# Start-up section reordered: adaLN loads chunk by chunk, token-major weight load and its hi/lo split in two halves, root schedule moved earlier

A Trainium2 kernel in raw Bass, reviewed for correctness before it was run.

## The reference

~~~python
import jax, jax.numpy as jnp
from jax import lax
import numpy as np
D_MODEL = 1024
BATCH = 1
SEQ = 1024
DEPTH = 1
HEAD_DIM = 64
Q_BLOCK = 128
CONV_WIDTH = 3
CONV_CH = 256
DSA_HEADS = 4
IDX_HEADS = 4
IDX_DIM = 64
DSA_TOPK_MAX = 256
FOX_HEADS = 4
SWA_HEADS = 4
SWA_KV_HEADS = 2
WINDOW = 128
N_BRANCH = 4
BRANCH_WIDTH = 256
D_FF = -(-8 * D_MODEL // (3 * 256)) * 256
RMS_EPS = 1e-6
N_MOD = 6
IN_SIZES = (
    CONV_CH, CONV_CH, CONV_CH,
    DSA_HEADS * HEAD_DIM, HEAD_DIM, HEAD_DIM,
    IDX_HEADS * IDX_DIM, IDX_DIM, IDX_HEADS,
    FOX_HEADS * HEAD_DIM, FOX_HEADS * HEAD_DIM, FOX_HEADS * HEAD_DIM, FOX_HEADS,
    SWA_HEADS * HEAD_DIM, SWA_KV_HEADS * HEAD_DIM, SWA_KV_HEADS * HEAD_DIM,
    N_BRANCH * D_MODEL,
)
IN_WIDTH = sum(IN_SIZES)
kernel_name = "hybrid_gated_parallel_mixers"
def _split(z, sizes):
    offs = [int(o) for o in np.cumsum(sizes)[:-1]]
    return jnp.split(z, offs, axis=-1)
def _alibi_slopes(n):
    return jnp.asarray(2.0 ** (-8.0 * np.arange(1, n + 1) / n), dtype=jnp.float32)
def _rmsnorm(x, g):
    xf = x.astype(jnp.float32)
    y = xf * lax.rsqrt(jnp.mean(xf * xf, axis=-1, keepdims=True) + RMS_EPS)
    return (y * g.astype(jnp.float32)).astype(x.dtype)
def _to_blocks(a, bsz, nb):
    return jnp.moveaxis(a.reshape(bsz, nb, Q_BLOCK, *a.shape[2:]), 1, 0)
def _short_conv(u, b_gate, c_gate, w_conv):
    z = c_gate * u
    kern = w_conv[:, None, :].astype(z.dtype)
    y = lax.conv_general_dilated(z, kern, window_strides=(1,), padding=[(CONV_WIDTH - 1, 0)],
                                 dimension_numbers=('NWC', 'WIO', 'NWC'),
                                 feature_group_count=z.shape[-1])
    return b_gate * y
def _dsa(q, k, v, qi, ki, wi, slopes):
    bsz, L = q.shape[:2]
    nb = L // Q_BLOCK
    topk = min(DSA_TOPK_MAX, L // 4)
    scale = HEAD_DIM ** -0.5
    key_pos = jnp.arange(L)
    def blk(args):
        qb, qib, wib, t0 = args
        qpos = t0 + jnp.arange(Q_BLOCK)
        s = jnp.einsum('bqhd,bkd->bqhk', qib, ki).astype(jnp.float32)
        score = jnp.einsum('bqh,bqhk->bqk', wib.astype(jnp.float32), jax.nn.relu(s))
        causal = key_pos[None, :] <= qpos[:, None]
        score = jnp.where(causal[None], score, -jnp.inf)
        _, idx = lax.top_k(score, topk)
        kg = jax.vmap(lambda kb, ib: kb[ib])(k, idx)
        vg = jax.vmap(lambda vb, ib: vb[ib])(v, idx)
        dist = qpos[None, :, None] - idx
        logits = jnp.einsum('bqhd,bqkd->bhqk', qb, kg).astype(jnp.float32) * scale
        logits = logits - slopes[None, :, None, None] * dist[:, None].astype(jnp.float32)
        logits = jnp.where((dist >= 0)[:, None], logits, -jnp.inf)
        p = jax.nn.softmax(logits, axis=-1).astype(vg.dtype)
        return jnp.einsum('bhqk,bqkd->bqhd', p, vg)
    out = lax.map(blk, (_to_blocks(q, bsz, nb), _to_blocks(qi, bsz, nb), _to_blocks(wi, bsz, nb),
                        jnp.arange(nb) * Q_BLOCK))
    return jnp.moveaxis(out, 0, 1).reshape(bsz, L, DSA_HEADS * HEAD_DIM)
def _fox(q, k, v, f_logit):
    bsz, L = q.shape[:2]
    nb = L // Q_BLOCK
    scale = HEAD_DIM ** -0.5
    F = jnp.cumsum(jax.nn.log_sigmoid(f_logit.astype(jnp.float32)), axis=1)
    Ft = jnp.moveaxis(F, 1, 2)
    Fq_blocks = jnp.moveaxis(Ft.reshape(bsz, FOX_HEADS, nb, Q_BLOCK), 2, 0)
    key_pos = jnp.arange(L)
    def blk(args):
        qb, Fq, t0 = args
        qpos = t0 + jnp.arange(Q_BLOCK)
        logits = (jnp.einsum('bqhd,bkhd->bhqk', qb, k).astype(jnp.float32) * scale
                  + Fq[..., None] - Ft[:, :, None, :])
        causal = key_pos[None, :] <= qpos[:, None]
        logits = jnp.where(causal, logits, -jnp.inf)
        p = jax.nn.softmax(logits, axis=-1).astype(v.dtype)
        return jnp.einsum('bhqk,bkhd->bqhd', p, v)
    out = lax.map(blk, (_to_blocks(q, bsz, nb), Fq_blocks, jnp.arange(nb) * Q_BLOCK))
    return jnp.moveaxis(out, 0, 1).reshape(bsz, L, FOX_HEADS * HEAD_DIM)
def _swa(q, k, v, sinks, slopes):
    bsz, L = q.shape[:2]
    nb = L // Q_BLOCK
    G = SWA_HEADS // SWA_KV_HEADS
    scale = HEAD_DIM ** -0.5
    qb = q.reshape(bsz, nb, Q_BLOCK, SWA_KV_HEADS, G, HEAD_DIM)
    def band(a):
        a = a.reshape(bsz, nb, Q_BLOCK, SWA_KV_HEADS, HEAD_DIM)
        prev = jnp.pad(a[:, :-1], ((0, 0), (1, 0), (0, 0), (0, 0), (0, 0)))
        return jnp.concatenate([prev, a], axis=2)
    kb, vb = band(k), band(v)
    logits = jnp.einsum('bnqhgd,bnshd->bnhgqs', qb, kb).astype(jnp.float32) * scale
    i = jnp.arange(Q_BLOCK)[:, None]
    j = jnp.arange(2 * Q_BLOCK)[None, :]
    dist = i - j + Q_BLOCK
    key_ok = (jnp.arange(nb)[:, None, None] * Q_BLOCK + j[None] - Q_BLOCK) >= 0
    valid = (dist >= 0)[None] & (dist < WINDOW)[None] & key_ok
    sl = slopes.reshape(SWA_KV_HEADS, G)
    logits = logits - sl[None, None, :, :, None, None] * dist.astype(jnp.float32)
    logits = jnp.where(valid[None, :, None, None], logits, -jnp.inf)
    sink = jnp.broadcast_to(sinks.astype(jnp.float32).reshape(SWA_KV_HEADS, G)[None, None, :, :, None, None],
                            logits.shape[:-1] + (1,))
    p = jax.nn.softmax(jnp.concatenate([logits, sink], axis=-1), axis=-1)[..., :-1].astype(vb.dtype)
    out = jnp.einsum('bnhgqs,bnshd->bnqhgd', p, vb)
    return out.reshape(bsz, L, SWA_HEADS * HEAD_DIM)
def _mixer(h, w_in, conv_w, fox_bias, swa_sinks, w_branch, w_o, swa_slopes, dsa_slopes):
    bsz, L, _ = h.shape
    z = h @ w_in
    (a_u, a_b, a_c, d_q, d_k, d_v, d_qi, d_ki, d_wi,
     f_q, f_k, f_v, f_f, s_q, s_k, s_v, g) = _split(z, IN_SIZES)
    heads = lambda t, n, dh: t.reshape(bsz, L, n, dh)
    y_a = _short_conv(a_u, a_b, a_c, conv_w)
    y_d = _dsa(heads(d_q, DSA_HEADS, HEAD_DIM), d_k, d_v, heads(d_qi, IDX_HEADS, IDX_DIM),
               d_ki, d_wi, dsa_slopes)
    y_f = _fox(heads(f_q, FOX_HEADS, HEAD_DIM), heads(f_k, FOX_HEADS, HEAD_DIM),
               heads(f_v, FOX_HEADS, HEAD_DIM), f_f + fox_bias)
    y_s = _swa(heads(s_q, SWA_HEADS, HEAD_DIM), heads(s_k, SWA_KV_HEADS, HEAD_DIM),
               heads(s_v, SWA_KV_HEADS, HEAD_DIM), swa_sinks, swa_slopes)
    ys = jnp.stack([y_a, y_d, y_f, y_s], axis=2)
    proj = jnp.einsum('blnc,ncd->blnd', ys, w_branch)
    gates = jax.nn.sigmoid(g.reshape(bsz, L, N_BRANCH, D_MODEL))
    return jnp.sum(gates * proj, axis=2) @ w_o
def setup_inputs(seed: int = 0) -> dict:
    key = jax.random.key(seed)
    ks = jax.random.split(key, 16)
    nrm = lambda k, shape, s: jax.random.normal(k, shape, jnp.float32) * s
    return {
        "x": nrm(ks[0], (BATCH, SEQ, D_MODEL), 1.0),
        "c": nrm(ks[1], (BATCH, D_MODEL), 1.0),
        "w_ada": nrm(ks[2], (DEPTH, D_MODEL, N_MOD * D_MODEL), 0.5 * D_MODEL ** -0.5),
        "b_ada": nrm(ks[3], (DEPTH, N_MOD * D_MODEL), 0.02),
        "norm_g": 1.0 + nrm(ks[4], (DEPTH, 4, D_MODEL), 0.05),
        "w_in": nrm(ks[5], (DEPTH, D_MODEL, IN_WIDTH), D_MODEL ** -0.5),
        "conv_w": nrm(ks[6], (DEPTH, CONV_WIDTH, CONV_CH), CONV_WIDTH ** -0.5),
        "fox_bias": 2.0 + nrm(ks[7], (DEPTH, FOX_HEADS), 0.5),
        "swa_sinks": nrm(ks[8], (DEPTH, SWA_HEADS), 0.5),
        "w_branch": nrm(ks[9], (DEPTH, N_BRANCH, BRANCH_WIDTH, D_MODEL), BRANCH_WIDTH ** -0.5),
        "w_o": nrm(ks[10], (DEPTH, D_MODEL, D_MODEL), D_MODEL ** -0.5),
        "w_gate": nrm(ks[11], (DEPTH, D_MODEL, D_FF), D_MODEL ** -0.5),
        "w_up": nrm(ks[12], (DEPTH, D_MODEL, D_FF), D_MODEL ** -0.5),
        "w_down": nrm(ks[13], (DEPTH, D_FF, D_MODEL), D_FF ** -0.5),
    }
def reference(x, c, w_ada, b_ada, norm_g, w_in, conv_w, fox_bias, swa_sinks, w_branch, w_o,
              w_gate, w_up, w_down):
    slopes = _alibi_slopes(SWA_HEADS + DSA_HEADS)
    swa_slopes, dsa_slopes = slopes[:SWA_HEADS], slopes[SWA_HEADS:]
    for l in range(DEPTH):
        mod = jax.nn.silu(c) @ w_ada[l] + b_ada[l]
        sh1, sc1, g1, sh2, sc2, g2 = [m[:, None, :] for m in jnp.split(mod, N_MOD, axis=-1)]
        h = _rmsnorm(x, norm_g[l, 0]) * (1.0 + sc1) + sh1
        y = _mixer(h, w_in[l], conv_w[l], fox_bias[l], swa_sinks[l], w_branch[l], w_o[l],
                   swa_slopes, dsa_slopes)
        x = x + g1 * _rmsnorm(y, norm_g[l, 1])
        h = _rmsnorm(x, norm_g[l, 2]) * (1.0 + sc2) + sh2
        y = (jax.nn.silu(h @ w_gate[l]) * (h @ w_up[l])) @ w_down[l]
        x = x + g2 * _rmsnorm(y, norm_g[l, 3])
    return x
_drawn_inputs = setup_inputs
def setup_inputs(seed=0):
    import zlib
    import numpy as np
    out = dict(_drawn_inputs(seed))
    spreads = {}
    factors = {'fox_bias': 2.905, 'swa_sinks': 8.0}
    for name, (base, spread) in spreads.items():
        noise = np.random.default_rng([zlib.crc32(name.encode()), seed]).standard_normal(out[name].shape)
        drawn = base * np.exp(spread * noise) if base else spread * noise
        out[name] = __import__('jax').numpy.asarray(drawn.astype(out[name].dtype))
    for name, factor in factors.items():
        out[name] = (out[name] * factor).astype(out[name].dtype)
    return out
~~~

## The kernel before

This version passed the check below.

Parts that the change does not touch are left out, as marked.

~~~python
from contextlib import ExitStack, contextmanager
import concourse.bass as bass
from concourse import mybir
F32 = mybir.dt.float32
F32R = mybir.dt.float32r
BF16 = mybir.dt.bfloat16
ALU = mybir.AluOpType
ACT = mybir.ActivationFunctionType
P = 128
D = 1024
L = 1024
KT = D // P
TT = L // P
HALF = 512
HD = 64
HEADS = 4
BW = 256
BT = BW // P
FF = -(-8 * D // (3 * 256)) * 256
FT = FF // P
FG = FT // 2
TOPK = min(256, L // 4)
KB0 = TOPK // P
WINDOW = 128
EPS = 1e-6
BIG = 1e30
TAKEN = -3e38
VD, VF, VS, VWI, VFF = 0, 64, 320, 448, 452
VN = 456
T_IDX, T_CONV, T_FOX, T_SWA, T_AFS = 0, 3, 9, 13, 16
T_DSA = T_AFS + 3 * KT
T_GD = T_DSA + 3
T_WO = T_GD + KT
T_FFN = T_WO + KT
GT = (KT + BT) * P
FFN_AT = (0, 1, 3, 5)
FFN_AHEAD = ((1,), (2, 3), (4, 5), (6,))
U_FOX, U_SWA, U_DSA = 0, HEADS * TT, HEADS * TT + TT
O_FOX, O_SWA, O_DSA = 0, 2 * TT, 3 * TT
# ... lines 40 to 59 left out
def build(nc, x, w_z, w_v, w_gates, w_o, w_ffn, w_ada, cols, rows, per_head, consts, window_bias, distance, out):
    with ExitStack() as ctx:
        def sb(name, shape, dt=F32):
            return ctx.enter_context(nc.sbuf_tensor(name, shape, dt))
        def sem(name):
            return ctx.enter_context(nc.semaphore(name))
# ... lines 66 to 92 left out
        ps = ctx.enter_context(nc.psum_tensor("ps", [P, 8, HALF], F32))
        mix_dram = nc.dram_tensor("mix_dram", (P, KT, L), F32, kind="Internal").ap()
# ... lines 95 to 99 left out
        h_hi, h_lo = h_t[:, 0], h_t[:, 1]
        xs = region_a[:, :].rearrange("p (t n) -> p t n", t=8)
        z = xs
        lg = [xs[:, 4], xs[:, 5]]
        pt = [xs[:, 6], xs[:, 7]]
        spare = xs[:, 3]
        conv_z = region_a[:, 4 * L:4 * L + L + 2]
        vn = region_b[:, 0:TT * VN].rearrange("p (t n) -> p t n", t=TT)
        sc_at, at = {}, TT * VN
        for b in range(KB0, TT):
            sc_at[b] = region_b[:, at:at + (b + 1) * P]
            at += (b + 1) * P
        y_tok = [region_b[:, at:at + BW], diag[:, :, :].rearrange("p a n -> p (a n)")]
        raw_v = region_b[:, TT * VN:TT * VN + KT * VN]
        ada_raw = [region_b[:, i * D:(i + 1) * D] for i in range(3)]
        ada_sum2 = region_b[:, TT * VN:TT * VN + 4 * D].rearrange("p (c n) -> p c n", c=4)
        x1 = region_b[:, :].rearrange("p (t n) -> p t n", t=8)
        ada_sum1 = region_c[:, :].rearrange("p (c n) -> p c n", c=2)
        forget = ada_sum1
        y_s = region_c[:, :].rearrange("p (c n) -> p c n", c=BT)
        g_row = [region_c[:, 0:L], region_c[:, L:2 * L]]
        h_tmp = region_d[:, :]
        sig = region_d[:, 0:HALF]
        prj = region_d[:, HALF:L]
        act2 = [sig, prj]
        def y_hi(buf):
            return y_t[:, buf, 0]
        def y_lo(buf):
            return y_t[:, buf, 1]
        vw = y_t[:, :, :, :, :].rearrange("p a b c n -> p (a b c n)")
        vw_hi = vw[:, 0:KT * VN].rearrange("p (k n) -> p k n", k=KT)
        vw_lo = vw[:, 4 * L:4 * L + KT * VN].rearrange("p (k n) -> p k n", k=KT)
        s_pack = sem("s_pack")
        s_rows = sem("s_rows")
        s_xt = [sem(f"s_xt{t}") for t in range(TT)]
        s_x = sem("s_x")
        s_ada = [sem(f"s_ada{i}") for i in range(3)]
        s_ada_used = sem("s_ada_used")
        s_raw = [sem("s_raw0"), sem("s_raw1")]
        s_rawv = sem("s_rawv")
        s_w_hi = sem("s_w_hi")
        s_w_lo = sem("s_w_lo")
        s_vw_hi = sem("s_vw_hi")
        s_vw_lo = sem("s_vw_lo")
        s_silu = sem("s_silu")
        s_mod = sem("s_mod")
        s_root = sem("s_root")
        s_norm = sem("s_norm")
        s_ht = sem("s_ht")
        s_hval = sem("s_hval")
        pool_order = sem("pool_order")
        s_h_hi = sem("s_h_hi")
        s_h = sem("s_h")
# ... lines 153 to 216 left out
        def group_turned(u, y):
            kind, b, h = units[u]
            src = group_bank(u)[:, BW:2 * BW].rearrange("p (c n) -> p c n", c=BT)
            q = slice(b * P, (b + 1) * P)
            if kind == "fox":
                return y[:, h // 2, q], src[:, 0]
# ... lines 223 to 228 left out
        def z_dest(T, half):
            c = slice(half * HALF, (half + 1) * HALF)
            if T < T_CONV:
                return z[:, T, c], 1.0
# ... lines 233 to 237 left out
            elif T < T_AFS:
                j = T - T_SWA
            elif T < T_GD:
                j = T - T_DSA
            else:
                return z[:, T - T_WO, c], 1.0
            return z[:, j, c], HD ** -0.5 if j < 2 else 1.0
        def w_slot(T):
            return T % 2
        def gate_tiles(T):
            return T_AFS <= T < T_DSA or T_GD <= T < T_WO
        def width(T):
            return GT if gate_tiles(T) else D
        branch_buf = {"A": 0, "F": 1, "S": 0, "D": 1}
        afs = [("A", T_AFS), ("F", T_AFS + KT), ("S", T_AFS + 2 * KT)]
        block = ctx.enter_context(nc.Block())
        @block.sync
        def _(sp):
            sp.dma_start(col_pack[:, :], cols).then_inc(s_pack, 16)
            sp.dma_start(head_pack[:, :], per_head).then_inc(s_pack, 16)
            sp.dma_start(const[:, :, :], consts).then_inc(s_pack, 16)
            sp.dma_start(raw_v, w_v).then_inc(s_rawv, 16)
            def ada_load(n, chunk, k):
                if n >= 3:
                    sp.wait_ge(s_ada_used, n - 2)
                sp.dma_start(ada_raw[n % 3], w_ada[chunk, k]).then_inc(s_ada[n % 3], 16)
            def tile_load(T, src, i=0, step=0):
                if T >= 2:
                    sp.wait_ge(s_w_lo, T - 1 + i * step)
                sp.dma_start(raw[:, T % 2, 0:src.shape[-1]], src).then_inc(s_raw[T % 2], 16)
            def x_load(t):
                sp.dma_start(xs[:, t], x[t * P:(t + 1) * P, :]).then_inc(s_xt[t], 16)
            x_load(0)
            x_load(1)
            for k in range(KT):
                for chunk in range(2):
                    ada_load(2 * k + chunk, chunk, k)
            for t in range(2, TT):
                x_load(t)
            for T in range(T_AFS):
                tile_load(T, w_z[T])
                if T == T_CONV:
                    sp.wait_ge(s_h, 2 * TT)
                    sp.dma_start(region_d[:, :], window_bias).then_inc(s_table, 16)
            with sp.Fori(0, 3 * KT // 2) as i:
                for j in range(2):
                    tile_load(T_AFS + j, w_gates[i * 2 + j], i, 2)
            tile_load(T_DSA, w_z[T_AFS])
            tile_load(T_DSA + 1, w_z[T_AFS + 1])
            for dt in range(KT):
                sp.wait_ge(s_mix, MIX0 + 2 * (2 * KT + dt + 1))
                sp.dma_start(mix_dram[:, dt, :], z[:, dt]).then_inc(s_spill, 16)
            sp.dma_start(region_d[:, :], distance).then_inc(s_table, 16)
            tile_load(T_DSA + 2, w_z[T_AFS + 2])
            for j in range(2):
                tile_load(T_GD + j, w_gates[3 * KT + j])
            sp.wait_ge(s_of, O_DSA + TT)
            sp.wait_ge(s_spill, 16 * KT)
            for dt in range(KT):
                sp.dma_start(z[:, dt], mix_dram[:, dt, :]).then_inc(s_refill, 16)
            for k in range(KT):
                for j in range(4):
                    ada_load(2 * KT + 4 * k + j, 2 + j, k)
                T = T_GD + 2 + k
                tile_load(T, w_gates[3 * KT + T - T_GD] if T < T_WO else w_o[T - T_WO])
            sp.wait_ge(s_ada_used, 6 * KT)
            for j in range(2):
                sp.dma_start(ada_raw[1 + j], rows[j:j + 1, :].partition_broadcast(P)).then_inc(s_rows, 16)
                sp.dma_start(g_row[j], rows[2 + j:3 + j, :].partition_broadcast(P)).then_inc(s_rows, 16)
            for dt in range(2, 4):
                tile_load(T_WO + dt, w_o[dt])
            sp.wait_ge(s_mod, 4)
            for t in range(TT):
                sp.dma_start(x1[:, t], x[t * P:(t + 1) * P, :]).then_inc(s_x, 16)
            for dt in range(4, KT):
                tile_load(T_WO + dt, w_o[dt])
            with sp.Fori(0, FG) as i:
                for j in range(6):
                    tile_load(T_FFN + j, w_ffn[i * 6 + j], i, 6)
            for t in range(TT):
                sp.wait_ge(s_final, t + 1)
                sp.dma_start(out[t * P:(t + 1) * P, :], x1[:, t]).then_inc(s_out, 16)
            sp.wait_ge(s_out, 16 * TT)
        @block.tensor
        def _(pe):
# ... lines 323 to 326 left out
            def tile_half(o, slot, half, k0=0, n=KT, m_hi=h_hi, m_lo=h_lo):
                for k in range(n):
                    w = slice((k0 + k) * P, (k0 + k + 1) * P)
                    c = slice(half * HALF, (half + 1) * HALF)
                    mm = product(o, w_t[:, slot, 0, w], w_t[:, slot, 1, w], m_hi[:, k, c], m_lo[:, k, c],
                                 k == 0, k == n - 1)
                return mm
            def turn_x(t):
                pe.wait_ge(s_norm, t + 1)
                if t >= 2:
                    pe.wait_ge(s_hval, 2 * (t - 1))
                for k in range(KT):
                    mm = pe.transpose(ps[:, 2 * (t % 2) + k // 4, (k % 4) * P:(k % 4 + 1) * P],
                                      xs[:, t, k * P:(k + 1) * P], ident)
                mm.then_inc(s_ht, 1)
            def norm_x1(t):
                pe.wait_ge(s_norm, TT + t + 1)
                pe.wait_ge(s_hval, 2 * (TT + t - 1))
                for k in range(KT):
                    mm = pe.matmul(ps[:, 2 * (t % 2) + k // 4, (k % 4) * P:(k % 4 + 1) * P],
                                   x1[:, t, k * P:(k + 1) * P], diag[:, t % 2, :], start=True, stop=True)
                mm.then_inc(s_ht, 1)
            pe.wait_ge(s_pack, 48)
            for t in range(2):
                turn_x(t)
            pe.wait_ge(s_ada_used, 2 * KT)
            for c in range(2):
                for k in range(KT):
                    mm = pe.matmul(ps[:, 5, c * KT + k:c * KT + k + 1], ada_sum1[:, c, k * P:(k + 1) * P],
                                   ones[:, 0:1], start=True, stop=True)
            mm.then_inc(s_mod, 1)
            def token_major(t):
                pe.wait_ge(s_h, 2 * (t + 1))
                if t >= 2:
                    pe.wait_ge(s_vn, t - 1)
                c = slice(t * P, (t + 1) * P)
                for k in range(KT):
                    mm = product(ps[:, 4 + t % 2, 0:VN], h_hi[:, k, c], h_lo[:, k, c], vw_hi[:, k, :],
                                 vw_lo[:, k, :], k == 0, k == KT - 1)
                mm.then_inc(s_v, 1)
            pe.wait_ge(s_vw_lo, 1)
            pe.wait_ge(s_mod, 2)
            for t in range(2, TT):
                turn_x(t)
                token_major(t - 2)
            token_major(TT - 2)
            token_major(TT - 1)
            def z_group(T0, n):
                for T in range(T0, T0 + n):
                    pe.wait_ge(s_w_lo, T + 1)
                    for half in range(2):
                        e = 2 * T + half
                        if e >= 2:
                            pe.wait_ge(s_zf, e - 1)
                        tile_half(ps[:, half, :], T % 2, half).then_inc(s_z, 1)
            pe.wait_ge(s_hval, 2 * TT)
            z_group(T_IDX, T_CONV - T_IDX)
            pe.wait_ge(s_zf, 2 * T_CONV)
            pe.wait_ge(s_vn, TT)
            r = 0
            for b in range(KB0, TT):
                for h in range(HEADS):
                    if r >= 2:
                        pe.wait_ge(s_relu, r - 1)
                    pp = slice((h % 2) * HD, (h % 2 + 1) * HD)
                    for c0 in range(0, (b + 1) * P, HALF):
                        c1 = min(c0 + HALF, (b + 1) * P)
# ... lines 394 to 408 left out
            def logits(u):
# ... lines 410 to 412 left out
                o = logits_ps(u)
                q = slice(b * P, (b + 1) * P)
                if kind == "swa":
                    for hh in range(HEADS):
                        pp = slice((hh // 2) * HD, (hh // 2 + 1) * HD)
                        c0 = 0 if b else P
                        mm = pe.matmul(o[:, hh * 2 * P + c0:(hh + 1) * 2 * P], z[pp, hh % 2, q],
                                       z[pp, 2, (b - 1) * P + c0:(b + 1) * P], start=True, stop=True)
                else:
                    pp = slice((h % 2) * HD, (h % 2 + 1) * HD)
                    key = z[pp, 2 + h // 2] if kind == "fox" else z[pp, 2]
                    masked = kind == "fox" or b < KB0
                    for c0 in range(0, (b + 1) * P, HALF):
                        c1 = min(c0 + HALF, (b + 1) * P)
                        here = masked and c1 == (b + 1) * P
                        mm = pe.matmul(o[:, c0:c1], z[pp, h // 2, q], key[:, c0:c1], start=True, stop=True)
                        if here:
# ... lines 430 to 443 left out
            def values(u):
                kind, b, h = units[u]
                g, first, last = group_of(u)
                pe.wait_ge(s_pt, u + 1)
                if first and g >= 2:
                    pe.wait_ge(s_of, g - 1)
                bank = group_bank(u)
# ... lines 451 to 457 left out
                for col, terms in parts:
                    for n, (c, block_, v0) in enumerate(terms):
                        mm = pe.matmul(bank[:, col * HD:(col + 1) * HD], pt[u % 2][:, c * P:(c + 1) * P],
                                       vn[:, block_, v0:v0 + HD], start=n == 0, stop=n == len(terms) - 1)
# ... lines 462 to 519 left out
            gate_pairs(T_GD, 1)
            pe.wait_ge(s_ada_used, 6 * KT)
            for j, chunk in ((0, 0), (1, 3)):
                for c in range(2):
                    mm = pe.matmul(ps[:, 4 + 2 * j + c, :], ones, ada_sum2[:, chunk, c * HALF:(c + 1) * HALF],
                                   start=True, stop=True)
            pe.wait_ge(s_zf, 2 * T_WO)
# ... lines 527 to 548 left out
            with pe.Fori(0, FG) as i:
# ... lines 550 to 557 left out
                for q in range(2 * TT):
# ... lines 559 to 564 left out
                    for f in range(2):
                        tok = slice(t * P, (t + 1) * P)
                        cc = slice(c * HALF, (c + 1) * HALF)
                        mm = product(ps[:, 4 + q % 4, :], y_t[:, 0, 0, f, tok], y_t[:, 0, 1, f, tok],
                                     y_t[:, 1, 0, f, cc], y_t[:, 1, 1, f, cc], f == 0, f == 1)
                    mm.then_inc(s_y, 1)
        @block.scalar
        def _(act):
            order = Order(act, act_order)
            def split_hi(T, i=0, step=0, n=None):
# ... lines 575 to 577 left out
                n = n or width(T)
                act.activation(w_t[:, T % 2, 0, 0:n], raw[:, T % 2, 0:n], ACT.Copy).then_inc(s_w_hi, 1)
            def z_group(T0, n):
                for T in range(T0, T0 + n):
                    split_hi(T + 1)
                    for half in range(2):
                        act.wait_ge(s_z, 2 * T + half + 1)
                        if T == T_CONV + 4 and half == 0:
                            act.wait_ge(s_prod, 1)
                        if T == T_CONV + 5 and half == 0:
                            act.wait_ge(s_prod, 2)
                        if T == T_FOX and half == 0:
                            act.wait_ge(s_conv, BT)
                        if T == T_DSA and half == 0:
                            act.wait_ge(s_spill, 16 * KT)
                        dst, scale = z_dest(T, half)
                        act.activation(dst, ps[:, half, :], ACT.Copy, scale=scale).then_inc(s_zf, 1)
            def h_hi_part(v):
                act.wait_ge(s_hval, v + 1)
                t, kh = (v // 2) % TT, v % 2
                act.activation(h_hi[:, 4 * kh:4 * kh + 4, t * P:(t + 1) * P],
                               h_tmp[:, kh * HALF:(kh + 1) * HALF].rearrange("p (k n) -> p k n", k=4),
                               ACT.Copy).then_inc(s_h_hi, 1)
            def square_sum(src, col, bank=6):
                order.then_wait(act.activation(ps[:, bank:bank + 2, :].rearrange("p a n -> p (a n)"), src, ACT.Square,
                                               accum_out=stat[:, col:col + 1]))
            def roots(c0, c1, s):
                act.activation(root[:, c0:c1], stat[:, c0:c1], ACT.Sqrt, scale=1.0 / D,
                               bias=eps[:, 0:1]).then_inc(s, 1)
            act.wait_ge(s_pack, 48)
            act.activation(silu_c[:, :], c_col, ACT.Silu).then_inc(s_silu, 1)
            act.wait_ge(s_rawv, 16)
            act.activation(vw_hi, raw_v.rearrange("p (k n) -> p k n", k=KT), ACT.Copy).then_inc(s_vw_hi, 1)
            act.wait_ge(s_mix, MIX0)
            def v_out(t):
                act.wait_ge(s_v, t + 1)
                act.activation(vn[:, t, :], ps[:, 4 + t % 2, 0:VN], ACT.Copy).then_inc(s_vn, 1)
            for t in range(TT + 1):
                if t < TT:
                    act.wait_ge(s_xt[t], 16)
                    square_sum(xs[:, t], t)
                    roots(t, t + 1, s_root)
                if t >= 1:
                    h_hi_part(2 * (t - 1))
                    h_hi_part(2 * (t - 1) + 1)
                if t == 3:
                    split_hi(0)
                if t >= 3:
                    v_out(t - 3)
            v_out(TT - 2)
            v_out(TT - 1)
            act.wait_ge(s_fabs, 1)
            order.then_wait(act.activation(lf[:, 1, :], lf[:, 1, :], ACT.Exp, scale=-1.0))
            act.activation(lf[:, 1, :], lf[:, 1, :], ACT.Ln, bias=ones[:, 0:1]).then_inc(s_fln, 1)
            z_group(T_IDX, T_CONV - T_IDX)
            r = 0
            for b in range(KB0, TT):
                for h in range(HEADS):
                    n = (b + 1) * P
                    act.wait_ge(s_s, r + 1)
                    if r >= 2:
                        act.wait_ge(s_score, r - 1)
                    act.activation(lg[r % 2][:, 0:n], logits_ps(r)[:, 0:n], ACT.Relu).then_inc(s_relu, 1)
                    r += 1
            z_group(T_CONV, T_FOX - T_CONV)
            for c in range(BT):
                act.wait_ge(s_conv, c + 1)
                act.activation(y_hi(0)[:, c], pt[c], ACT.Copy).then_inc(s_ya_hi, 1)
            z_group(T_FOX, T_SWA - T_FOX)
            def group_hi(u):
# ... lines 648 to 651 left out
                dst, src = group_turned(u, y_hi(1))
                act.activation(dst, src, ACT.Copy).then_inc(s_o_hi, 1)
            def exponentials(u):
                kind, b, h = units[u]
                g, first, _ = group_of(u)
                s = u % 2
                act.wait_ge(s_neg, u + 1)
                if first and g >= 4:
                    act.wait_ge(s_y_tok, g - 3)
                if kind == "swa":
# ... lines 662 to 671 left out
            def attention(u0, n):
                end = u0 + n
                exponentials(u0)
                for u in range(u0, end):
# ... lines 676 to 684 left out
                    else:
                        dst, src = pt[u % 2][:, 0:(b + 1) * P], bank[:, 0:(b + 1) * P]
                    act.activation(dst, src, ACT.Copy).then_inc(s_pt, 1)
                    if u >= u0 + 2:
                        group_hi(u - 2)
# ... lines 690 to 695 left out
            def gate_pairs(T0, m0):
                with act.Fori(0, KT // 2) as i:
                    for j in range(2):
                        T = T0 + j
                        split_hi(T + 1, i, 2, GT)
                        for half in range(2):
                            act.wait_ge(s_z, i * 4 + (2 * T + half + 1))
                            act.wait_ge(s_mix, i * 4 + (MIX0 + m0 + 2 * j + half))
                            act.activation(sig, ps[:, half, :], ACT.Sigmoid)
                            act.activation(prj, ps[:, 2 + half, :], ACT.Copy).then_inc(s_zf, 1)
            gate_pairs(T_AFS, 0)
            act.activation(y_hi(0), y_s, ACT.Copy).then_inc(s_ys_hi, 1)
            gate_pairs(T_AFS + KT, 2 * KT)
            gate_pairs(T_AFS + 2 * KT, 4 * KT)
# ... lines 710 to 713 left out
            for dt in range(KT):
                act.activation(h_hi[:, dt], z[:, dt], ACT.Copy).then_inc(s_mix_hi, 1)
            z_group(T_WO, KT)
            act.wait_ge(s_x, 16 * TT)
            def o_root(t):
                act.wait_ge(s_ot, t + 1)
                square_sum(ps[:, 4:6, :].rearrange("p a n -> p (a n)"), TT + t)
                roots(TT + t, TT + t + 1, s_oroot)
            o_root(0)
            for t in range(TT + 1):
                if t < TT:
                    act.wait_ge(s_x1, t + 1)
                    square_sum(x1[:, t], 2 * TT + t)
                    roots(2 * TT + t, 2 * TT + t + 1, s_root)
                if t + 1 < TT:
                    o_root(t + 1)
                if t >= 1:
                    h_hi_part(2 * (TT + t - 1))
                    h_hi_part(2 * (TT + t - 1) + 1)
            def ffn_group(i, last):
                def split(m):
                    T = T_FFN + m
# ... lines 736 to 738 left out
                    else:
                        j = {0: 0, 1: 1, 3: 2, 5: 3, 6: 4}[m]
                        act.wait_ge(s_z, i * 8 + (2 * (T_FFN + j) - 2))
                        dst = w_t[:, (T_FFN + j) % 2, 0, 0:D]
                    act.activation(dst, raw[:, T % 2, 0:D], ACT.Copy).then_inc(s_w_hi, 1)
                for j in range(4):
                    for m in FFN_AHEAD[j]:
# ... lines 746 to 748 left out
                    for half in range(2):
                        n = 2 * f + half
                        c = slice(half * HALF, (half + 1) * HALF)
                        if up:
                            act.wait_ge(s_a, i * 4 + (n + 1))
                            act.activation(y_hi(0)[:, f, c], act2[half], ACT.Copy).then_inc(s_a_hi, 1)
                        else:
                            act.wait_ge(s_z, i * 8 + (2 * (T_FFN + j) + half + 1))
# ... lines 757 to 760 left out
                ffn_group(i, False)
            ffn_group(FG - 1, True)
            for t in range(TT):
                act.wait_ge(s_yf, 4 + 16 * (FG - 1) + 2 * (t + 1))
                square_sum(z[:, t], t, 0)
                roots(t, t + 1, s_yroot)
        @block.gpsimd
        def _(pool):
            order = Order(pool, pool_order)
            pool.memset(eps[:, :], EPS).then_inc(s_mix, 1)
            def split_lo(T, i=0, step=0, n=None):
                n = n or width(T)
                pool.wait_ge(s_w_hi, T + 1 + i * step)
                pool.tensor_tensor(w_t[:, T % 2, 1, 0:n], raw[:, T % 2, 0:n],
                                   w_t[:, T % 2, 0, 0:n].bitcast(F32), ALU.subtract).then_inc(s_w_lo, 1)
            def h_lo_part(v):
                pool.wait_ge(s_h_hi, v + 1)
                t, kh = (v // 2) % TT, v % 2
                at = (slice(None), slice(4 * kh, 4 * kh + 4), slice(t * P, (t + 1) * P))
                pool.tensor_tensor(h_lo[at], h_tmp[:, kh * HALF:(kh + 1) * HALF].rearrange("p (k n) -> p k n", k=4),
                                   h_hi[at].bitcast(F32), ALU.subtract).then_inc(s_h, 1)
            pool.wait_ge(s_vw_hi, 1)
            pool.tensor_tensor(vw_lo, raw_v.rearrange("p (k n) -> p k n", k=KT), vw_hi.bitcast(F32),
                               ALU.subtract).then_inc(s_vw_lo, 1)
            for t in range(TT):
                h_lo_part(2 * t)
                h_lo_part(2 * t + 1)
                if t == 2:
                    split_lo(0)
            for T in range(1, T_AFS + 1):
                split_lo(T)
            def gate_pairs(T0, first):
                with order.loop(KT // 2, 0 if first else 4) as i:
                    for j in range(2):
                        T = T0 + j
                        split_lo(T + 1, i, 2, GT)
                        for half in range(2):
                            c = slice(half * HALF, (half + 1) * HALF)
                            pool.wait_ge(s_zf, i * 4 + (2 * T + half + 1))
                            mix = z[:, i * 2 + j, c]
                            if first:
                                pool.tensor_tensor(mix, sig, prj, ALU.mult).then_inc(s_mix, 1)
                            else:
                                order.then_wait(pool.tensor_tensor(sig, sig, prj, ALU.mult))
                                pool.tensor_tensor(mix, mix, sig, ALU.add).then_inc(s_mix, 1)
            gate_pairs(T_AFS, True)
            pool.wait_ge(s_ys_hi, 1)
            pool.tensor_tensor(y_lo(0), y_s, y_hi(0).bitcast(F32), ALU.subtract).then_inc(s_ys, 1)
            pool.wait_ge(s_mix, MIX0 + 2 * KT)
            gate_pairs(T_AFS + KT, False)
            pool.wait_ge(s_mix, MIX0 + 4 * KT)
            gate_pairs(T_AFS + 2 * KT, False)
            for T in range(T_DSA + 1, T_GD + 1):
                split_lo(T)
            pool.wait_ge(s_refill, 16 * KT)
            gate_pairs(T_GD, False)
            for T in range(T_WO + 1, T_FFN + 1):
                split_lo(T)
            for v in range(2 * TT, 4 * TT):
                h_lo_part(v)
            pool.wait_ge(s_ot, TT)
            for q in range(4):
                pool.memset(region_a[:, q * 2 * L:(q + 1) * 2 * L], 0.0).then_inc(s_yf, 1)
            def ffn_group(i, last):
                def split(m):
                    T = T_FFN + m
                    pool.wait_ge(s_w_hi, i * 6 + (T + 1))
                    if m in (2, 4):
                        hi, lo = y_hi(1)[:, m // 2 - 1, :], y_lo(1)[:, m // 2 - 1, :]
                    else:
                        slot = (T_FFN + {0: 0, 1: 1, 3: 2, 5: 3, 6: 4}[m]) % 2
                        hi, lo = w_t[:, slot, 0, 0:D], w_t[:, slot, 1, 0:D]
                    pool.tensor_tensor(lo, raw[:, T % 2, 0:D], hi.bitcast(F32), ALU.subtract).then_inc(s_w_lo, 1)
                for j in range(4):
                    for m in FFN_AHEAD[j]:
                        if m < 6 or not last:
                            split(m)
                    for half in range(2) if j in (1, 3) else ():
                        f = j // 2
                        c = slice(half * HALF, (half + 1) * HALF)
                        pool.wait_ge(s_a_hi, i * 4 + (2 * f + half + 1))
                        pool.tensor_tensor(y_lo(0)[:, f, c], act2[half], y_hi(0)[:, f, c].bitcast(F32),
                                           ALU.subtract).then_inc(s_a_lo, 1)
            with pool.Fori(0, FG - 1) as i:
                ffn_group(i, False)
            ffn_group(FG - 1, True)
            for t in range(TT):
                pool.wait_ge(s_y_norm, t + 1)
                pool.tensor_tensor(x1[:, t], x1[:, t], z[:, t], ALU.add).then_inc(s_final, 1)
        @block.vector
        def _(dve):
            order = Order(dve, dve_order)
            dve.wait_ge(s_pack, 48)
            dve.tensor_copy(ident_b[:, :], ident)
            order.mark(dve.tensor_copy(tri_b[:, :], tri))
            def ada(n, k, dst):
                dve.wait_ge(s_ada[n % 3], 16 * (n // 3 + 1))
                src, s = ada_raw[n % 3], silu_c[:, k:k + 1]
                if k == 0:
                    ins = dve.tensor_scalar(dst, src, s, None, ALU.mult)
                else:
                    dve.wait_ge(s_ada_used, n - (1 if n < 2 * KT else 3))
                    ins = dve.scalar_tensor_tensor(dst, src, s, dst, ALU.mult, ALU.add)
                ins.then_inc(s_ada_used, 1)
            def normed_x(t):
                dve.wait_ge(s_root, t + 1)
                order.then_wait(dve.reciprocal(rstd[:, t:t + 1], root[:, t:t + 1]))
                dve.tensor_scalar(xs[:, t], xs[:, t], rstd[:, t:t + 1], None, ALU.mult).then_inc(s_norm, 1)
            dve.wait_ge(s_silu, 1)
            for k in range(KT):
                for chunk in range(2):
                    ada(2 * k + chunk, k, ada_sum1[:, chunk])
                if k in (2, 4):
                    normed_x(k // 2 - 1)
            def mod_columns(at, i, g):
                dve.tensor_tensor(mod_col[:, i, :], at[:, 0:KT], bias_col[i], ALU.add)
                order.then_wait(dve.tensor_tensor(mod_col[:, i + 1, :], at[:, KT:2 * KT], bias_col[i + 1], ALU.add))
                return dve.scalar_tensor_tensor(mod_col[:, i + 1, :], mod_col[:, i + 1, :], 1.0, g, ALU.add, ALU.mult)
            dve.wait_ge(s_mod, 1)
            mod_columns(ps[:, 5, :], 0, g0_col).then_inc(s_mod, 1)
            dve.wait_ge(s_mod, 2)
            def make_diag(t, col):
                if t >= 2:
                    dve.wait_ge(s_ht, TT + t - 1)
                dve.tensor_scalar(diag[:, t % 2, :], ident, rstd[:, col:col + 1], None, ALU.mult) \
                   .then_inc(s_norm, 1)
            def h_values(count, i):
                dve.wait_ge(s_ht, count + 1)
                for kh in range(2):
                    v = 2 * count + kh
                    if v >= 2:
                        dve.wait_ge(s_h, v - 1)
                    for k in range(4):
                        kk = 4 * kh + k
                        ins = dve.tensor_scalar(h_tmp[:, kk * P:(kk + 1) * P],
# ... lines 896 to 899 left out
            for t in range(TT):
                h_values(t, 0)
                if t + 2 < TT:
                    normed_x(t + 2)
            dve.wait_ge(s_vn, TT)
            f3, fa, fe = (lf[:, i, :].rearrange("p (t h) -> p t h", t=TT) for i in (0, 1, 2))
# ... lines 906 to 910 left out
            order.then_wait(dve.scalar_tensor_tensor(lf[:, 2, :], lf[:, 0, :], 0.0, lf[:, 1, :], ALU.min,
                                                     ALU.subtract))
            r = 0
            for b in range(KB0, TT):
# ... lines 915 to 940 left out
            for c in range(BT):
                dve.wait_ge(s_conv, c + 1)
                dve.wait_ge(s_ya_hi, c + 1)
                dve.tensor_tensor(y_lo(0)[:, c], pt[c], y_hi(0)[:, c].bitcast(F32), ALU.subtract).then_inc(s_ya, 1)
            def top_k(blocks):
                order.wait()
                with dve.Fori(0, TOPK // 8):
                    for n, b in enumerate(blocks):
                        dve.max(top8[:, n, :], sc_at[b])
                    dve.drain()
                    for n, b in enumerate(blocks):
                        dve.match_replace(sc_at[b], top8[:, n, :], sc_at[b], TAKEN)
                    dve.drain()
# ... lines 954 to 999 left out
            def group_lo(u):
# ... lines 1001 to 1008 left out
                else:
                    dve.wait_ge(s_o_hi, (g if kind == "fox" else g - TT) + 1)
                    dst, src = group_turned(u, y_lo(1))
                    hi, _ = group_turned(u, y_hi(1))
                    dve.tensor_tensor(dst, src, hi.bitcast(F32), ALU.subtract).then_inc(s_of, 1)
            def biased(u):
                kind, b, h = units[u]
# ... lines 1016 to 1070 left out
            for k in range(KT):
                for j in range(4):
                    ada(2 * KT + 4 * k + j, k, ada_sum2[:, j])
            for dt in range(KT):
                dve.wait_ge(s_mix_hi, dt + 1)
                dve.tensor_tensor(h_lo[:, dt], z[:, dt], h_hi[:, dt].bitcast(F32), ALU.subtract).then_inc(s_mix_lo, 1)
            dve.wait_ge(s_rows, 64)
            dve.wait_ge(s_mod, 3)
# ... lines 1079 to 1086 left out
            for t in range(TT + 1):
# ... lines 1088 to 1095 left out
                if t < TT:
                    dve.wait_ge(s_root, TT + t + 1)
                    c = 2 * TT + t
                    order.then_wait(dve.reciprocal(rstd[:, c:c + 1], root[:, c:c + 1]))
# ... lines 1100 to 1106 left out
            def ffn_group(i, last):
# ... lines 1108 to 1113 left out
                for q in range(2 * TT):
# ... lines 1115 to 1117 left out
                    dve.tensor_tensor(dst, ps[:, 4 + q % 4, :], dst, ALU.add).then_inc(s_yf, 1)
                    if last and c and t >= 1:
                        y_norm(t - 1)
            with dve.Fori(0, FG - 1) as i:
# ... lines 1122 to 1136 left out
def kernel(x, c, w_ada, b_ada, norm_g, w_in, conv_w, fox_bias, swa_sinks, w_branch, w_o, w_gate, w_up, w_down):
# ... lines 1138 to 1189 left out
    for name, a in feeds.items():
        a = np.ascontiguousarray(a)
        arrays[f"in_{name}"] = a
        args[name] = nc.dram_tensor(f"in_{name}", a.shape, mybir.dt.from_np(a.dtype), kind="ExternalInput").ap()
    args["out"] = nc.dram_tensor("out", (L, D), F32, kind="ExternalOutput").ap()
# ... lines 1195 to 1198 left out
~~~

## The change

The start of the kernel is rearranged so that the first x tiles and the first modulation chunk no longer queue behind the large `w_v` load. The two adaLN chunks are streamed one after the other. Each is followed by one half of `raw_v`, and the high/low split of the token-major weights and the first token-major product work half by half. ScalarE computes the first two row roots before it splits weights and then keeps its roots ahead of the `h_hi` copies, so VectorE can normalise early tiles between the two adaLN chunks.

~~~diff
--- before.py
+++ after.py
@@ -126,10 +126,11 @@
             return y_t[:, buf, 0]
         def y_lo(buf):
             return y_t[:, buf, 1]
         vw = y_t[:, :, :, :, :].rearrange("p a b c n -> p (a b c n)")
-        vw_hi = vw[:, 0:KT * VN].rearrange("p (k n) -> p k n", k=KT)
-        vw_lo = vw[:, 4 * L:4 * L + KT * VN].rearrange("p (k n) -> p k n", k=KT)
+        vw_hi_flat, vw_lo_flat = vw[:, 0:KT * VN], vw[:, 4 * L:4 * L + KT * VN]
+        vw_hi, vw_lo = (v.rearrange("p (k n) -> p k n", k=KT) for v in (vw_hi_flat, vw_lo_flat))
+        vw_half = [slice(i * KT // 2 * VN, (i + 1) * KT // 2 * VN) for i in range(2)]
         s_pack = sem("s_pack")
         s_rows = sem("s_rows")
         s_xt = [sem(f"s_xt{t}") for t in range(TT)]
         s_x = sem("s_x")
@@ -255,9 +256,8 @@
         def _(sp):
             sp.dma_start(col_pack[:, :], cols).then_inc(s_pack, 16)
             sp.dma_start(head_pack[:, :], per_head).then_inc(s_pack, 16)
             sp.dma_start(const[:, :, :], consts).then_inc(s_pack, 16)
-            sp.dma_start(raw_v, w_v).then_inc(s_rawv, 16)
             def ada_load(n, chunk, k):
                 if n >= 3:
                     sp.wait_ge(s_ada_used, n - 2)
                 sp.dma_start(ada_raw[n % 3], w_ada[chunk, k]).then_inc(s_ada[n % 3], 16)
@@ -268,11 +268,12 @@
             def x_load(t):
                 sp.dma_start(xs[:, t], x[t * P:(t + 1) * P, :]).then_inc(s_xt[t], 16)
             x_load(0)
             x_load(1)
-            for k in range(KT):
-                for chunk in range(2):
-                    ada_load(2 * k + chunk, chunk, k)
+            for chunk in range(2):
+                for k in range(KT):
+                    ada_load(chunk * KT + k, chunk, k)
+                sp.dma_start(raw_v[:, vw_half[chunk]], w_v[:, vw_half[chunk]]).then_inc(s_rawv, 16)
             for t in range(2, TT):
                 x_load(t)
             for T in range(T_AFS):
                 tile_load(T, w_z[T])
@@ -348,10 +349,10 @@
                 mm.then_inc(s_ht, 1)
             pe.wait_ge(s_pack, 48)
             for t in range(2):
                 turn_x(t)
-            pe.wait_ge(s_ada_used, 2 * KT)
             for c in range(2):
+                pe.wait_ge(s_ada_used, (c + 1) * KT)
                 for k in range(KT):
                     mm = pe.matmul(ps[:, 5, c * KT + k:c * KT + k + 1], ada_sum1[:, c, k * P:(k + 1) * P],
                                    ones[:, 0:1], start=True, stop=True)
             mm.then_inc(s_mod, 1)
@@ -360,8 +361,10 @@
                 if t >= 2:
                     pe.wait_ge(s_vn, t - 1)
                 c = slice(t * P, (t + 1) * P)
                 for k in range(KT):
+                    if t == 0 and k == KT // 2:
+                        pe.wait_ge(s_vw_lo, 2)
                     mm = product(ps[:, 4 + t % 2, 0:VN], h_hi[:, k, c], h_lo[:, k, c], vw_hi[:, k, :],
                                  vw_lo[:, k, :], k == 0, k == KT - 1)
                 mm.then_inc(s_v, 1)
             pe.wait_ge(s_vw_lo, 1)
@@ -605,22 +608,29 @@
                 act.activation(root[:, c0:c1], stat[:, c0:c1], ACT.Sqrt, scale=1.0 / D,
                                bias=eps[:, 0:1]).then_inc(s, 1)
             act.wait_ge(s_pack, 48)
             act.activation(silu_c[:, :], c_col, ACT.Silu).then_inc(s_silu, 1)
-            act.wait_ge(s_rawv, 16)
-            act.activation(vw_hi, raw_v.rearrange("p (k n) -> p k n", k=KT), ACT.Copy).then_inc(s_vw_hi, 1)
             act.wait_ge(s_mix, MIX0)
+            def vw_hi_half(i):
+                act.wait_ge(s_rawv, 16 * (i + 1))
+                act.activation(vw_hi_flat[:, vw_half[i]], raw_v[:, vw_half[i]], ACT.Copy).then_inc(s_vw_hi, 1)
+            def x_root(t):
+                act.wait_ge(s_xt[t], 16)
+                square_sum(xs[:, t], t)
+                roots(t, t + 1, s_root)
             def v_out(t):
                 act.wait_ge(s_v, t + 1)
                 act.activation(vn[:, t, :], ps[:, 4 + t % 2, 0:VN], ACT.Copy).then_inc(s_vn, 1)
-            for t in range(TT + 1):
-                if t < TT:
-                    act.wait_ge(s_xt[t], 16)
-                    square_sum(xs[:, t], t)
-                    roots(t, t + 1, s_root)
-                if t >= 1:
-                    h_hi_part(2 * (t - 1))
-                    h_hi_part(2 * (t - 1) + 1)
+            x_root(0)
+            x_root(1)
+            vw_hi_half(0)
+            vw_hi_half(1)
+            x_root(2)
+            for t in range(1, TT + 1):
+                h_hi_part(2 * (t - 1))
+                h_hi_part(2 * (t - 1) + 1)
+                if t + 2 < TT:
+                    x_root(t + 2)
                 if t == 3:
                     split_hi(0)
                 if t >= 3:
                     v_out(t - 3)
@@ -778,11 +788,12 @@
                 t, kh = (v // 2) % TT, v % 2
                 at = (slice(None), slice(4 * kh, 4 * kh + 4), slice(t * P, (t + 1) * P))
                 pool.tensor_tensor(h_lo[at], h_tmp[:, kh * HALF:(kh + 1) * HALF].rearrange("p (k n) -> p k n", k=4),
                                    h_hi[at].bitcast(F32), ALU.subtract).then_inc(s_h, 1)
-            pool.wait_ge(s_vw_hi, 1)
-            pool.tensor_tensor(vw_lo, raw_v.rearrange("p (k n) -> p k n", k=KT), vw_hi.bitcast(F32),
-                               ALU.subtract).then_inc(s_vw_lo, 1)
+            for i, part in enumerate(vw_half):
+                pool.wait_ge(s_vw_hi, i + 1)
+                pool.tensor_tensor(vw_lo_flat[:, part], raw_v[:, part], vw_hi_flat[:, part].bitcast(F32),
+                                   ALU.subtract).then_inc(s_vw_lo, 1)
             for t in range(TT):
                 h_lo_part(2 * t)
                 h_lo_part(2 * t + 1)
                 if t == 2:
@@ -858,21 +869,22 @@
                 src, s = ada_raw[n % 3], silu_c[:, k:k + 1]
                 if k == 0:
                     ins = dve.tensor_scalar(dst, src, s, None, ALU.mult)
                 else:
-                    dve.wait_ge(s_ada_used, n - (1 if n < 2 * KT else 3))
+                    dve.wait_ge(s_ada_used, n - (0 if n < 2 * KT else 3))
                     ins = dve.scalar_tensor_tensor(dst, src, s, dst, ALU.mult, ALU.add)
                 ins.then_inc(s_ada_used, 1)
             def normed_x(t):
                 dve.wait_ge(s_root, t + 1)
                 order.then_wait(dve.reciprocal(rstd[:, t:t + 1], root[:, t:t + 1]))
                 dve.tensor_scalar(xs[:, t], xs[:, t], rstd[:, t:t + 1], None, ALU.mult).then_inc(s_norm, 1)
             dve.wait_ge(s_silu, 1)
             for k in range(KT):
-                for chunk in range(2):
-                    ada(2 * k + chunk, k, ada_sum1[:, chunk])
-                if k in (2, 4):
-                    normed_x(k // 2 - 1)
+                ada(k, k, ada_sum1[:, 0])
+            normed_x(0)
+            normed_x(1)
+            for k in range(KT):
+                ada(KT + k, k, ada_sum1[:, 1])
             def mod_columns(at, i, g):
                 dve.tensor_tensor(mod_col[:, i, :], at[:, 0:KT], bias_col[i], ALU.add)
                 order.then_wait(dve.tensor_tensor(mod_col[:, i + 1, :], at[:, KT:2 * KT], bias_col[i + 1], ALU.add))
                 return dve.scalar_tensor_tensor(mod_col[:, i + 1, :], mod_col[:, i + 1, :], 1.0, g, ALU.add, ALU.mult)
~~~

## The check

The check is the build for the chip, then a run in the instruction-level simulator with its race detector on. The run must end, and the outputs must be finite and agree with the reference within bounds. The ways it can end:

A. it passes
B. a data race: two accesses to the same memory (SBUF, PSUM or DRAM) that nothing orders, a PSUM bank conflict among them
C. a semaphore race: a wait that different increments can meet, or an increment or clear that is not ordered with a wait and can change what the wait sees
D. deadlock or hang: instructions wait on each other for ever, whether the build finds the cycle, the simulator stops, or the run times out
E. NaN or inf turns up in an output or on the way
F. wrong values: finite, but they differ from the reference by more than the check allows
G. a read of memory that was never written or still holds another tile's data, or an access out of bounds
H. the build refuses the kernel: no space, an operand or instruction that the hardware rules do not allow, or a check of the builder such as low-precision accumulation
I. the chip stops the program with an error

## The review, before the run

**`s_rawv` (least trusted).** Before the change one DMA raised it and one wait read it. Now SP issues `raw_v[:, vw_half[chunk]]` twice, each with `.then_inc(s_rawv, 16)`. ScalarE waits for `16 * (i + 1)`, that is 16 and then 32. The wait for 16 means "half 0 has landed" only if half 1 cannot raise the semaphore before half 0 has landed.

What stands between the two issues on SP is `ada_load` n = 8..15, which waits `s_ada_used >= n - 2`, at most 13. That count comes from VectorE. `ada(12)` needs its own `s_ada` load and, through `normed_x(0)` and `normed_x(1)`, `s_root >= 2`. ScalarE raises `s_root` in `x_root(0)` and `x_root(1)`, before `vw_hi_half(0)` waits on `s_rawv`. Nothing in that chain waits for the first `raw_v` DMA or for ScalarE's read of it.

Both DMAs may therefore be in flight on one semaphore, and increments of either can make up the 16. The Trainium skill's "DMA: Bandwidth & Descriptors" says completion on one issuing queue is not FIFO, and that each in-flight transfer needs its own semaphore.

The rest of the kernel keeps that rule or waits for the total. `s_xt` has one semaphore per tile. `s_ada` and `s_raw` rotate with a consumer wait before reuse. `s_pack`, `s_rows` and `s_x` are awaited at their totals (48, 64, `16 * TT`), as is `s_refill`. In likely timing half 0 lands first, so values would be right; the objection is to the ordering. Two semaphores, or an SP wait on `s_vw_hi >= 1` before the second load, would close it.

**adaLN slots.** Load n waits for `s_ada_used >= n - 2`, so `ada(n - 3)` has finished with slot `n % 3`. VectorE's wait `16 * (n // 3 + 1)` fits that. Safe.

**adaLN accumulation.** Successive n now update the same `ada_sum1[:, chunk]`. The wait became `n - 0`, which covers `ada(n - 1)`. n = 8 starts a new column set without a wait. The second phase keeps `n - 3`. Safe.

**PE modulation sums.** The waits are `(c + 1) * KT` = 8 and 16. Chunk 0 is complete at 8, while VectorE writes only `ada_sum1[:, 1]`. Bank 5 is read only after `s_mod`. ScalarE's squares use banks 6 and 7, and the x transposes use 0 to 3. No bank meeting.

**Half split.** `vw_half` is 0:1824 and 1824:3648, exactly k = 0..3 and 4..7. PE waits `s_vw_lo >= 1` first, then 2 at `t == 0 and k == KT // 2`. Later tiles follow in program order. Pool waits `s_vw_hi` 1, 2 and raises `s_vw_lo` twice. Safe.

**Region reuse.** `raw_v` starts at 3648 in `region_b`, clear of `ada_raw` (0:3072). `vn` overwrites `ada_raw` only after `s_v`, which follows PE's wait for 16 `s_ada_used`. Scores overwrite `raw_v` only after `s_vn`, hence after the Pool subtraction.

**Deadlock.** `vw_hi_half(1)` needs SP past n = 15, hence `s_ada_used` 13, hence `s_root` 2, already given. `x_root(2)` needs `x_load(2)`, issued straight after the second half. `h_hi_part(0)` needs `s_mod`, which needs only the 16 adaLN steps and the first transposes. `v_out(0)` comes after `h_hi` of tile 2 and is served by `token_major(0)`. No cycle found.

**Roots.** Indices 0..7 are each issued once: 0, 1, 2, then `t + 2` for t = 1..5. `s_root` stays in order. `normed_x(t)` overwrites `xs[:, t]` only after the square and root of t.

**Shapes and numerics.** Slicing `w_v[:, ...]` needs a flat 2-D feed. The flat `raw_v` destination suggests that, though the declaration is not shown. The split arithmetic is unchanged.

Chances: A 0.20, B 0.06, C 0.67, D 0.02, E 0.01, F 0.01, G 0.01, H 0.02, I 0.00.

Forecast: C.

## The result

The version passed the check.

## Which parts matter

Each of these was run through the same check:

- the change without its part at lines 259 to 274 (from `sp.dma_start(raw_v, w_v).then_inc(s_rawv, 16)`) of the kernel before: deadlocked ("DeadlockException: Deadlock detected! / simulate(): machine quiescent with 31 timeline(s) still parked — deadlock: /   core 0 I-421: parked on SemWait { wait: SyncWait { sync_type: semaphore, id: 125, ant_name: Some("s_norm"), wait_mode: sem_ge_imm, wait_value: Some(3), wait_reg: None }, receive_overhead_ns: 12 }")
- the change without its part at lines 615 to 784 (from `for t in range(TT + 1):`) of the kernel before: deadlocked ("DeadlockException: Deadlock detected! / simulate(): machine quiescent with 39 timeline(s) still parked — deadlock: /   core 0 I-421: parked on SemWait { wait: SyncWait { sync_type: semaphore, id: 121, ant_name: Some("s_vw_lo"), wait_mode: sem_ge_imm, wait_value: Some(1), wait_reg: None }, receive_overhead_ns: 12 }")

## Why

The version passes, so the check accepted the sharing of `s_rawv` that the review distrusted. The code contains an order that can account for it.

**Two loads on `s_rawv`.** SP issues half 0 of `raw_v` behind adaLN loads 0..7. It then issues loads 8..15, and half 1 after them. `sp.wait_ge(s_ada_used, n - 2)` holds load 15 until `s_ada_used` is 13, so `ada(12)` has finished.

VectorE ran `ada(12)` only after `dve.wait_ge(s_ada[n % 3], 16 * (n // 3 + 1))`, here `s_ada[0]` at 80. That is the total of loads 0, 3, 6, 9 and 12, so load 12 had landed in full. Load 12 was issued after half 0 from the same engine.

The Trainium skill ("DMA: Bandwidth & Descriptors") says a semaphore increment lands only after every earlier write from that SDMA engine, and that a 128-partition transfer uses all 16 engines. If both transfers have that shape, load 12's full count implies that half 0 and its 16 increments have landed. Half 1 is issued later still, so a wait for 16 can then only be met by half 0. Issuing both halves back to back would remove this order (not run).

**ScalarE's order.** `x_root(0)` and `x_root(1)` stand before `vw_hi_half(1)`, and this is needed. VectorE places `normed_x(0)` and `normed_x(1)` between `ada(7)` and `ada(8)`. With `vw_hi_half(1)` ahead of `x_root(1)`, `s_ada_used` would stop at 8 and load 11 would wait for 9. Half 1 would then never be issued, while ScalarE waited for 32 (not run).

**Counts across engines.** Two runs show that the pieces must move together.
- Without the SP part, the single old load raises `s_rawv` by 16 in all. In ScalarE's order `vw_hi_half(1)`, which waits for 32, stands before `x_root(2)`. VectorE's `normed_x(2)` follows `h_values(0, 0)` and needs `s_root` 3. On PE, `turn_x(2)` waits for `s_norm` 3, the wait in the report. So PE waits for VectorE, VectorE for ScalarE, and ScalarE for an increment nobody issues.
- Without the part from `for t in range(TT + 1):`, the old loop never calls `vw_hi_half`, and ScalarE's old whole split is already gone. That part runs to line 784, so Pool's old single subtraction is back as well. Pool's first wait, `s_vw_hi >= 1`, is never met, so its subtraction never raises `s_vw_lo`. PE's `pe.wait_ge(s_vw_lo, 1)`, ahead of its `turn_x(2)`, is the reported wait.

**adaLN chain.** Consecutive steps now update the same `ada_sum1[:, chunk]`. The wait became `n - (0 if n < 2 * KT else 3)`, so each step n with k > 0 of the first phase starts after step n - 1 has completed. Keeping `n - 1` would have left each in-place update unordered with the one before (not run).

**Modulation sums on PE.** `pe.wait_ge(s_ada_used, (c + 1) * KT)` gives 8 and 16, the points at which chunk 0 and chunk 1 are complete under the new order.

**Half-wise weights.** `vw_half` is 0:1824 and 1824:3648, which is k = 0..3 and k = 4..7. `pe.wait_ge(s_vw_lo, 2)` at `k == KT // 2` of tile 0 guards the second half. Without it the order would rest on `token_major(0)` starting at `s_h >= 2`, which Pool raises in `h_lo_part` calls that stand behind both subtractions in its program (not run).

**What is not settled.** Neither run tests the sharing of `s_rawv`; both fail on counts. The result does not show by which rule the race detector accepted it: per-queue order, the chain through load 12, or something else. The declarations of `region_b`, `w_ada` and `w_v` are left out, so the 128-partition shape is read from how the tiles are used.

## On a chip

The simulator pass does not show that half 0's increments always land before half 1's on a chip. By the DMA page of the Trainium skill that holds if load 12 runs on every SDMA engine that half 0 uses, which 128-partition patterns on both sides give; a reshaped load on fewer engines would no longer prove it. The shapes are inferred from the code, and no chip run is shown.

## The review in hindsight

The forecast was C and the version passed. The step that went wrong is "Nothing in that chain waits for the first `raw_v` DMA or for ScalarE's read of it." The second half of that sentence is true; the first does not hold if both transfers use all 16 engines, as their shapes suggest.

The review had already found that SP waits for up to 13 on `s_ada_used` and that "`ada(12)` needs its own `s_ada` load". It had also placed loads 8..15 between the two halves. It did not ask what load 12's completion says of half 0, issued before it on the same queue.

It also took the rule on completion order too widely. That rule's counterexample is a later one-engine transfer, which says nothing of the other fifteen engines. Here both transfers appear to span all sixteen, and the increment is ordered after earlier writes of its engine. The conclusion "Both DMAs may therefore be in flight on one semaphore" therefore did not follow.

Writing out SP's issue list (loads 0..7, half 0, loads 8..15, half 1) and marking which loads must have landed before the last issue would have shown this without a run. The remaining traces (slots, accumulation, PE waits, half split, deadlock, roots) agree with the pass. The review also rightly noted that half 0 would land first in likely timing.

## What to carry to other kernels

When two DMAs share a semaphore and a wait sits between their counts, look for a transfer issued between them whose full completion is awaited before the second is issued. Check that it was issued after the first on the same queue and that both use all 16 engines; if it misses an engine that the first one used, it says nothing of that engine's share. A semaphore of its own for each transfer in flight avoids the question. When one load is split into counted halves, change the issuer, the calls on each consumer and every threshold together: both runs with a part left out deadlocked on a count that nobody raised.
